# Attention slot pipeline: uniform half order, longer score-to-transpose distance, residue-ordered copies of q and k for the far scores, and a new interleave of side work

A Trainium2 kernel in Tile, reviewed for correctness before it was run.

## The reference

~~~python
import jax, jax.numpy as jnp
from jax import lax
import numpy as np
D_MODEL = 1024
BATCH = 1
SEQ = 1024
DEPTH = 1
CONV_CH = D_MODEL
CONV_WIDTH = 31
N_HEADS = 16
HEAD_DIM = 64
ATTN_DIM = N_HEADS * HEAD_DIM
DILATION_GROUPS = ((128, 1), (512, 4), (2048, 16))
ATTN_BLOCK = 128
D_FF = 2816
FFN_CONV_WIDTH = 3
EPS = 1e-6
SPLITS = (2 * CONV_CH, 2 * CONV_CH + ATTN_DIM, 2 * CONV_CH + 2 * ATTN_DIM, 2 * CONV_CH + 3 * ATTN_DIM)
IN_COLS = 2 * CONV_CH + 3 * ATTN_DIM + 2 * D_MODEL
kernel_name = "hybrid_conformer_conv_dilated_attn_block"
def rms_norm(x, g):
    xf = x.astype(jnp.float32)
    xf = xf * lax.rsqrt(jnp.mean(xf * xf, axis=-1, keepdims=True) + EPS)
    return (xf * g.astype(jnp.float32)).astype(x.dtype)
def causal_depthwise_conv(u, w, b):
    width, ch = w.shape
    out = lax.conv_general_dilated(
        u, w[:, None, :].astype(u.dtype), window_strides=(1,), padding=[(width - 1, 0)],
        dimension_numbers=('NWC', 'WIO', 'NWC'), feature_group_count=ch)
    return out + b.astype(u.dtype)
def alibi_slopes(n_heads):
    return 2.0 ** (-8.0 * jnp.arange(1, n_heads + 1, dtype=jnp.float32) / n_heads)
def dilated_window_attention(q, k, v, slopes, window, dilation):
    B, S, H, Dh = q.shape
    n_back = window // dilation
    L = S // dilation
    nb = -(-L // ATTN_BLOCK)
    Lp = nb * ATTN_BLOCK
    def to_sub(t):
        t = t.reshape(B, L, dilation, H, Dh).transpose(0, 2, 1, 3, 4).reshape(B * dilation, L, H, Dh)
        t = jnp.pad(t, ((0, 0), (0, Lp - L), (0, 0), (0, 0)))
        return t.reshape(B * dilation, nb, ATTN_BLOCK, H, Dh)
    def with_prev(t):
        prev = jnp.pad(t, ((0, 0), (1, 0), (0, 0), (0, 0), (0, 0)))[:, :-1]
        return jnp.concatenate([prev, t], axis=2)
    qb = to_sub(q)
    kc = with_prev(to_sub(k))
    vc = with_prev(to_sub(v))
    scores = jnp.einsum('nbqhd,nbkhd->nbhqk', qb, kc)
    steps = (jnp.arange(ATTN_BLOCK)[:, None] + ATTN_BLOCK) - jnp.arange(2 * ATTN_BLOCK)[None, :]
    valid = (steps >= 0) & (steps <= n_back)
    first_block = (jnp.arange(nb) == 0)[:, None, None]
    prev_cols = (jnp.arange(2 * ATTN_BLOCK) < ATTN_BLOCK)[None, None, :]
    valid = valid[None] & ~(first_block & prev_cols)
    dist = (steps * dilation).astype(jnp.float32)
    scores = scores - slopes[:, None, None] * dist
    scores = jnp.where(valid[None, :, None], scores, -jnp.inf)
    m = jnp.max(scores, axis=-1, keepdims=True)
    p = jnp.exp(scores - m)
    den = jnp.sum(p, axis=-1)
    o = jnp.einsum('nbhqk,nbkhd->nbqhd', p, vc) / jnp.swapaxes(den, 2, 3)[..., None]
    lse = jnp.swapaxes(m[..., 0] + jnp.log(den), 2, 3)
    def from_sub(t):
        rest = t.shape[3:]
        t = t.reshape(B, dilation, Lp, *rest)[:, :, :L]
        return jnp.swapaxes(t, 1, 2).reshape(B, S, *rest)
    return from_sub(o), from_sub(lse)
def setup_inputs(seed: int = 0) -> dict:
    key = jax.random.key(seed)
    ks = jax.random.split(key, 18)
    f32 = jnp.float32
    def nrm(k, shape, scale):
        return jax.random.normal(k, shape, f32) * scale
    return {
        'x': nrm(ks[0], (BATCH, SEQ, D_MODEL), 1.0),
        'norm1_g': 1.0 + nrm(ks[1], (DEPTH, D_MODEL), 0.1),
        'w_in': nrm(ks[2], (DEPTH, D_MODEL, IN_COLS), D_MODEL ** -0.5),
        'gate_b': nrm(ks[3], (DEPTH, 2 * D_MODEL), 0.02),
        'conv_w': nrm(ks[4], (DEPTH, CONV_WIDTH, CONV_CH), CONV_WIDTH ** -0.5),
        'conv_b': nrm(ks[5], (DEPTH, CONV_CH), 0.02),
        'conv_norm_g': 1.0 + nrm(ks[6], (DEPTH, CONV_CH), 0.1),
        'w_conv_out': nrm(ks[7], (DEPTH, CONV_CH, D_MODEL), CONV_CH ** -0.5),
        'q_norm_g': 1.0 + nrm(ks[8], (DEPTH, HEAD_DIM), 0.1),
        'k_norm_g': 1.0 + nrm(ks[9], (DEPTH, HEAD_DIM), 0.1),
        'w_attn_out': nrm(ks[10], (DEPTH, ATTN_DIM, D_MODEL), ATTN_DIM ** -0.5),
        'w_out': nrm(ks[11], (DEPTH, D_MODEL, D_MODEL), D_MODEL ** -0.5),
        'norm2_g': 1.0 + nrm(ks[12], (DEPTH, D_MODEL), 0.1),
        'w_up': nrm(ks[13], (DEPTH, D_MODEL, 2 * D_FF), D_MODEL ** -0.5),
        'ffn_conv_w': nrm(ks[14], (DEPTH, FFN_CONV_WIDTH, 2 * D_FF), FFN_CONV_WIDTH ** -0.5),
        'ffn_conv_b': nrm(ks[15], (DEPTH, 2 * D_FF), 0.02),
        'w_down': nrm(ks[16], (DEPTH, D_FF, D_MODEL), D_FF ** -0.5),
    }
def reference(x, norm1_g, w_in, gate_b, conv_w, conv_b, conv_norm_g, w_conv_out,
              q_norm_g, k_norm_g, w_attn_out, w_out, norm2_g, w_up, ffn_conv_w,
              ffn_conv_b, w_down):
    B, S, _ = x.shape
    slopes = alibi_slopes(N_HEADS)
    for l in range(DEPTH):
        h = rms_norm(x, norm1_g[l])
        z = h @ w_in[l].astype(h.dtype)
        glu_in, q, k, v, gate_logits = jnp.split(z, SPLITS, axis=-1)
        a_val, a_gate = jnp.split(glu_in, 2, axis=-1)
        a = a_val * jax.nn.sigmoid(a_gate)
        a = causal_depthwise_conv(a, conv_w[l], conv_b[l])
        a = jax.nn.silu(rms_norm(a, conv_norm_g[l]))
        y_a = a @ w_conv_out[l].astype(a.dtype)
        q = rms_norm(q.reshape(B, S, N_HEADS, HEAD_DIM), q_norm_g[l]).astype(jnp.float32) * HEAD_DIM ** -0.5
        k = rms_norm(k.reshape(B, S, N_HEADS, HEAD_DIM), k_norm_g[l]).astype(jnp.float32)
        v = v.reshape(B, S, N_HEADS, HEAD_DIM).astype(jnp.float32)
        outs, lses = [], []
        for window, dilation in DILATION_GROUPS:
            o_g, lse_g = dilated_window_attention(q, k, v, slopes, window, dilation)
            outs.append(o_g)
            lses.append(lse_g)
        mix = jax.nn.softmax(jnp.stack(lses), axis=0)
        o = jnp.einsum('gbsh,gbshd->bshd', mix, jnp.stack(outs))
        o = o.astype(x.dtype).reshape(B, S, ATTN_DIM)
        y_b = o @ w_attn_out[l].astype(o.dtype)
        g = jax.nn.sigmoid(gate_logits + gate_b[l].astype(gate_logits.dtype))
        g_a, g_b = jnp.split(g, 2, axis=-1)
        x = x + (g_a * y_a + g_b * y_b) @ w_out[l].astype(x.dtype)
        h = rms_norm(x, norm2_g[l])
        u = causal_depthwise_conv(h @ w_up[l].astype(h.dtype), ffn_conv_w[l], ffn_conv_b[l])
        u_val, u_gate = jnp.split(u, 2, axis=-1)
        x = x + (jax.nn.silu(u_gate) * u_val) @ w_down[l].astype(x.dtype)
    return x
_drawn_inputs = setup_inputs
def setup_inputs(seed=0):
    import zlib
    import numpy as np
    out = dict(_drawn_inputs(seed))
    spreads = {}
    factors = {'gate_b': 8.0, 'conv_b': 4.126, 'q_norm_g': 4.121, 'k_norm_g': 3.58, 'ffn_conv_b': 4.043}
    for name, (base, spread) in spreads.items():
        noise = np.random.default_rng([zlib.crc32(name.encode()), seed]).standard_normal(out[name].shape)
        drawn = base * np.exp(spread * noise) if base else spread * noise
        out[name] = __import__('jax').numpy.asarray(drawn.astype(out[name].dtype))
    for name, factor in factors.items():
        out[name] = (out[name] * factor).astype(out[name].dtype)
    return out
~~~

## The kernel before

This version passed the check below.

Parts that the change does not touch are left out, as marked.

~~~python
from collections import deque
from contextlib import ExitStack
import numpy as np
import concourse.bass as bass
import concourse.bacc as bacc
import concourse.tile as tile
from concourse import mybir
from concourse.bass_utils import run_bass_kernel_spmd
from concourse.masks import make_identity
from concourse._compat import with_exitstack
F32 = mybir.dt.float32
F32R = mybir.dt.float32r
AF = mybir.ActivationFunctionType
ALU = mybir.AluOpType
AX = mybir.AxisListType
PSUM = bass.MemoryType.PSUM
DRAM = bass.MemoryType.DRAM
P = 128
D = 1024
T = 1024
KT = D // P
H = 16
DH = 64
DFF = 2816
FT = DFF // P
CW = 31
FW = 3
EPS = 1e-6
LAG = 2
WARM = 7
FRONT = (1, 1, 1, 0, 0, 0, 1, 1)
BEHIND = (1, 0, 1, 1, 1, 0, 1, 0)
BACK = 8
START = (2, 1, 1, 1, 0, 0, 0, 0)
TAIL = (2, 1)
PLAIN = (10, 11)
LATE = (12, 13, 14, 15)
PAIRS = ((0, 1), (2, 3), (4, 5), (6, 7), (8, 9))
COVER = 15
C_CW = 0
C_CB = C_CW + KT * CW
C_CG = C_CB + KT
C_GB = C_CG + KT
C_FW = C_GB + 2 * KT
C_FB = C_FW + 2 * FT * FW
C_QG = C_FB + 2 * FT
C_KG = C_QG + 1
C_N = C_KG + 1
@with_exitstack
def block_kernel(ctx: ExitStack, tc: tile.TileContext, x, xT, x0, g2, pack, mask,
# ... lines 51 to 53 left out
    cst = ctx.enter_context(tc.tile_pool(name="cst", bufs=1))
    wp = ctx.enter_context(tc.tile_pool(name="wp", bufs=1))
    psA = ctx.enter_context(tc.tile_pool(name="psA", bufs=2, space=PSUM))
    psB = ctx.enter_context(tc.tile_pool(name="psB", bufs=4, space=PSUM))
    dr = ctx.enter_context(tc.tile_pool(name="dr", bufs=1, space=DRAM))
    def big_ps(name):
        return psA.tile([P, T], F32, tag="A", name=name)
    def bank_ps(name):
        return psB.tile([P, 512], F32, tag="B", name=name)
    pk = cst.tile([P, C_N], F32, name="pk")
    ident = cst.tile([P, P], F32, name="ident")
    ones = cst.tile([P, P], F32, name="ones")
    mhalf = cst.tile([P, 8], F32, name="mhalf")
    qkg = cst.tile([P, 1], F32, name="qkg")
    warm = cst.tile([P, 8], F32, name="warm")
    def split(hi, lo, src):
        act.activation(hi, src, AF.Copy)
        dve.tensor_tensor(out=lo, in0=src, in1=hi.bitcast(F32), op=ALU.subtract)
    def stage(src, name):
        raw = wp.tile([P, 1024], F32, tag="raw", bufs=4, name=f"raw_{name}")
        sp.dma_start(raw.rearrange("p (a b) -> p a b", a=src.shape[1]) if len(src.shape) == 3 else raw, src)
        return raw
    def wsplit(src, name):
        hi = wp.tile([P, 1024], F32R, tag="whi", bufs=4, name=f"hi_{name}")[:, : src.shape[1]]
        lo = wp.tile([P, 1024], F32R, tag="wlo", bufs=4, name=f"lo_{name}")[:, : src.shape[1]]
        split(hi, lo, src)
        return hi, lo
    def wpiece(src, name, raw=None):
        raw = stage(src, name) if raw is None else raw
        hi, lo = wsplit(raw, name)
        if len(src.shape) == 3:
# ... lines 85 to 111 left out
    def product(o, wh, wl, bh, bl, start):
        for k in range(4):
            pe.matmul(o, wh[:, k, :], bh[:, k, :], start=(start and k == 0), stop=False, skip_group_check=not start)
            pe.matmul(o, wh[:, k, :], bl[:, k, :], start=False, stop=False, skip_group_check=not start)
            end = pe.matmul(o, wl[:, k, :], bh[:, k, :], start=False, stop=(k == 3), skip_group_check=not start)
        return end
    four = lambda t: t.rearrange("p (a b) -> p a b", b=P)
# ... lines 119 to 122 left out
    dq = [[dr.tile([P, 4, T], F32R, name=f"dq{i}_{a}") for a in range(2)] for i in range(2)]
    dk = [[dr.tile([P, 4, T], F32R, name=f"dk{i}_{a}") for a in range(2)] for i in range(2)]
    dv = [dr.tile([T, 8, P], F32R, name=f"dv{i}") for i in range(2)]
    dst_ = [[dr.tile([512, 2], F32, name=f"dst{i}_{h}") for h in range(H)] for i in range(2)]
    dh = dr.tile([P, KT, T], F32, name="dh")
    db12 = [dr.tile([P, 4, 512], F32R, name=f"db12_{i}") for i in range(2)]
    dgate = [dr.tile([P, T], F32, name=f"dgate{i}") for i in range(16)]
    da = dr.tile([P, KT, T], F32, name="da")
    dya = [dr.tile([P, T], F32, name=f"dya{i}") for i in range(8)]
    do_ = [dr.tile([P, KT, T], F32, name=f"do{i}") for i in range(2)]
    dff = [dr.tile([P, T], F32, name=f"dff{i}") for i in range(FT)]
    dx2 = [dr.tile([P, D], F32, name=f"dx2_{i}") for i in range(8)]
    dform = [[dr.tile([P, 1024], F32R, name=f"dform{f}_{i}") for i in range(7)] for f in range(3)]
    HALVES = (slice(0, 512), slice(512, 1024))
# ... lines 137 to 148 left out
    def piece_high(age=0):
        if pieces and count[2] - pieces[0][3] >= age:
            hi, lo, src, _ = pieces.popleft()
            highs.append(act.activation(hi, src, AF.Copy))
            half_done.append((hi, lo, src))
    def one_piece():
# ... lines 155 to 157 left out
    def side_steps(hT, da, firsts, seconds):
        aT = []
        uses = []
        def ask_weights(src, name):
            raw = stage(src, name)
            hi = wp.tile([P, 1024], F32R, tag="whi", bufs=4, name=f"hi_{name}")
            lo = wp.tile([P, 1024], F32R, tag="wlo", bufs=4, name=f"lo_{name}")
# ... lines 165 to 172 left out
        def gate(c, half):
            def go(w):
                gp = bank_ps(f"gate_{c}_{half}")
                if c in seconds and half == 1:
                    if not aT:
                        aT.extend(hb_tiles(hb1, "aT"))
                    each = KT // len(seconds)
# ... lines 180 to 185 left out
                sg = cst.tile([P, 512], F32, tag="f2", bufs=2, name=f"gs_{c}_{half}")
                act.activation(sg, gp, AF.Copy)
                sp.dma_start(dgate[c][:, half * 512 : half * 512 + 512], sg)
                yield
            uses.append((w_ch[16 + c], f"gt{c}", go))
        def conv_out(c, half):
            def go(w):
                if c < 4 and half == 0:
                    ask_conv(1, 2 * c)
                yp = bank_ps(f"ya_{c}_{half}")
# ... lines 196 to 199 left out
                ya = cst.tile([P, 512], F32, tag="f2", bufs=2, name=f"ya_{c}_{half}")
                act.activation(ya, yp, AF.Copy)
                (sp if c < 4 else act).dma_start(dya[c][:, half * 512 : half * 512 + 512], ya)
                yield
# ... lines 204 to 219 left out
        for i, (_, n, go) in enumerate(uses):
            while len(got) < min(len(keys), keys.index(n) + 3):
                k = len(got)
                if k >= 4 and last[keys[k - 4]] >= i:
                    break
                w = ask_weights(src[keys[k]], keys[k])
# ... lines 226 to 237 left out
    edge = ctx.enter_context(tc.tile_pool(name="edge", bufs=1, side="right"))
    edge.tile([P, 248], F32, name="edge")
    hb1_cm = tc.tile_pool(name="hb1", bufs=1, side="right", reuse_waits="tile")
    hb1 = hb1_cm.__enter__()
    def hb_tiles(pl, name):
        t = [[pl.tile([P, KT, 512], F32R, tag=f"hb{a}{h}", name=f"{name}{a}{h}") for a in range(2)]
             for h in range(2)]
        return [[t[h][a] for h in range(2)] for a in range(2)]
    p1a_cm = tc.tile_pool(name="ph1a", bufs=1, side="right")
    p1a = p1a_cm.__enter__()
    p1_cm = tc.tile_pool(name="ph1", bufs=1)
    p1 = p1_cm.__enter__()
    if True:
        t4 = lambda name, dt=F32: p1a.tile([P, 1024], dt, tag="t4", bufs=4, name=name)
        g1c = p1.tile([P, KT], F32, name="g1c")
        bias2 = p1.tile([P, KT], F32, name="bias2")
        xt_ = [[p1.tile([P, CW - 1 + T], F32, tag="apad", bufs=10, name=f"xT{half}_{i}") for i in range(4)]
               for half in range(2)]
        xts = [[t[:, 0 if i or half else KT :][:, 0:T].rearrange("p (a b) -> p a b", a=2) for i, t in enumerate(ts)]
               for half, ts in enumerate(xt_)]
        xk = lambda half, k: xts[half][k // 2][:, k % 2, :]
        sides = lambda k: (slice(0, 256), slice(256, 512)) if k == 0 else (slice(0, 512),)
        of_piece = lambda ts, k: ts[k // 2][:, k % 2 * 512 : k % 2 * 512 + 512]
        raw0 = [wp.tile([P, 1024], F32, tag="raw", bufs=4, name=f"raw_gv{n}") for n in range(4)]
# ... lines 262 to 272 left out
        def natural(tt):
            xn[tt] = t4(f"xn_{tt}") if tt > 1 else p1.tile([P, CW - 1 + T], F32, tag="apad", bufs=10, name=f"xn_{tt}")[:, 0:T]
# ... lines 275 to 286 left out
        st1 = p1.tile([P, 2, 8], F32, name="st1")
        fr = p1.tile([P, 8], F32R, name="fr")
        ones_r = p1.tile([P, P], F32R, name="ones_r")
# ... lines 290 to 300 left out
        def diagonals(half):
            c = slice(4 * half, 4 * half + 4)
            dgs[half] = [p1.tile([P, 527], F32R, tag="csum", bufs=1, name=f"dg_{half}")[:, 0:512],
                         p1.tile([P, T], F32R, tag="sqacc", bufs=1, name=f"dgl_{half}")[:, 0:512]]
# ... lines 305 to 312 left out
        def high(half, k, scale=None):
            kw = {} if scale is None else {"scale": scale}
            act.activation(hT[0][half][:, k, :], xk(half, k), AF.Copy, **kw)
        def raw_high(k):
            if k:
# ... lines 318 to 329 left out
        wfirst = [[wp.tile([P, 1024], F32R, tag=t, bufs=4, name=f"{t}_gv{n}") for n in range(4)] for t in ("whi", "wlo")]
# ... lines 331 to 345 left out
        def padded(c):
            a = p1.tile([P, CW - 1 + T], F32, tag="apad", bufs=10, name=f"apad_{c}")
# ... lines 348 to 369 left out
        ENG = mybir.EngineType
        HH, HL, LH = ((0, 0),), ((0, 1),), ((1, 0),)
        a, b = range(4), range(4, 8)
        with tc.manual_schedule(engines={ENG.Activation, ENG.DVE, ENG.PE}):
# ... lines 374 to 419 left out
            rows[0] = p1.tile([P, T], F32, tag="sqacc", bufs=1, name="rb")[:, 0:512]
# ... lines 421 to 460 left out
        sqacc = p1.tile([P, T], F32, tag="sqacc", bufs=1, name="sqacc")
        taps = pk[:, C_CW : C_CW + KT * CW].rearrange("p (c j) -> p c j", c=KT)
        both = p1.tile([P, KT, 16], F32, name="both")
        def conv_branch():
# ... lines 465 to 468 left out
            for c in range(8):
                acc = p1.tile([P, CW - 1 + T], F32, tag="apad", bufs=10, name=f"cacc_{c}")[:, 0:T]
                e, s_ = acc[:, 0:512], acc[:, 512:1024]
                o = p1.tile([P, 513], F32, tag="codd", bufs=2, name=f"codd_{c}")
                z = p1.tile([P, 527], F32, tag="csum", bufs=1, name=f"csum_{c}")
# ... lines 474 to 498 left out
        def qkv_head(ch, tt, ps):
# ... lines 500 to 506 left out
            sq = p1a.tile([P, 512], F32, tag="sq", bufs=2, name=f"sq_{ch}_{tt}")
            ss = p1.tile([P, 8], F32, tag="ss8", bufs=2, name=f"ss8_{ch}_{tt}")
            rs = p1.tile([P, 8], F32, tag="rs8", bufs=2, name=f"rs8_{ch}_{tt}")
# ... lines 510 to 512 left out
            qn = p1a.tile([P, 512], F32, tag="qn", bufs=3, name=f"qn_{ch}_{tt}")
# ... lines 514 to 516 left out
        def qkv_tail(ch, tt, qn):
# ... lines 518 to 521 left out
            qh = p1a.tile([P, 512], F32R, tag="qh", bufs=2, name=f"qh_{ch}_{tt}")
            ql = p1a.tile([P, 512], F32R, tag="ql", bufs=2, name=f"ql_{ch}_{tt}")
            if kind == 0:
                act.activation(qh, pt, AF.Copy, scale=qkg)
                dve.scalar_tensor_tensor(out=ql, in0=pt, scalar=qkg, in1=qh.bitcast(F32),
                                         op0=ALU.mult, op1=ALU.subtract)
# ... lines 528 to 533 left out
        for ch in range(6):
            kind, g8 = ch % 3, ch // 3
            wpieces = [wpiece(w_qkv[kind * 2 + g8, :, 2 * j : 2 * j + 2, :], f"qkv{ch}_{j}") for j in range(4)]
            for tt in range(8):
# ... lines 538 to 540 left out
                if len(tails) > LAG:
                    t = tails.pop(0)
                    if t is not None:
                        qkv_tail(*t)
        assert all(t is None for t in tails)
        p1a_cm.__exit__(None, None, None)
        pT_cm = tc.tile_pool(name="phT", bufs=1, side="right", reuse_waits="tile")
# ... lines 548 to 558 left out
        form = {n: [pT.tile([P, 4, 512], F32R, name=f"g{n}{a}") for a in range(2)] for n in ("t1", "t2", "t4")}
# ... lines 560 to 570 left out
        def quarter(name):
            kind = name.split("_")[0]
            if kind in ("c11", "c21"):
                return cst.tile([P, 512], F32, tag="f2", bufs=2, name=name)
            if pool2:
                return pool2[0].tile([P, 512], F32, tag="gq" if kind == "c12" else "p3", bufs=2 if kind == "c12" else 1, name=name)
            if kind == "c12":
                return p1.tile([P, 513], F32, tag="codd", bufs=2, name=name)[:, 0:512]
            return p1.tile([P, 527], F32, tag="csum", bufs=1, name=name)[:, 0:512]
# ... lines 580 to 596 left out
        def conv_factors():
# ... lines 598 to 600 left out
            rs8 = p1.tile([P, 8], F32, name="crs8")
            cs8 = p1.tile([P, 8], F32, name="css8")
            rstd_of(rs8, pss[:, 0:8], D, cs8)
            return rs8
        def conv_spread(rs8):
            dgs = p1.tile([P, CW - 1 + T], F32, tag="apad", bufs=10, name="dgs")[:, 0:T].rearrange("p (a b) -> p a b", a=8)
# ... lines 607 to 614 left out
        def conv_result(c):
            ct = conv_acc[c]
            dve.tensor_tensor(out=ct, in0=ct, in1=sqacc, op=ALU.mult)
            ordered = conv_acc[c - 2] if c > 1 else p1.tile([P, CW - 1 + T], F32, tag="apad", bufs=10, name=f"ca_{c}")[:, 0:T]
# ... lines 619 to 621 left out
        def head(h):
            hp, r, g8 = h // 2, (h % 2) * DH, h // 8
            q = p2.tile([P, T], F32R, tag="q", bufs=2, name=f"q_{h}")
            kh = p2.tile([P, T], F32R, tag="kh", bufs=2, name=f"kh_{h}")
            kl = p2.tile([P, T], F32R, tag="kl", bufs=2, name=f"kl_{h}")
            m = p2.tile([P, 640], F32, tag="m", bufs=2, name=f"m_{h}")
            for s in range(2):
                fetch(q[s * DH : (s + 1) * DH, :], dq[g8][s][r : r + DH, hp % 4, :])
                fetch(kh[s * DH : (s + 1) * DH, :], dk[g8][0][r : r + DH, hp % 4, :])
                fetch(kl[s * DH : (s + 1) * DH, :], dk[g8][1][r : r + DH, hp % 4, :])
            sp.dma_start(m, mask[h])
            return q, kh, kl, m
        cover(COVER)
        firsts = [gate_weights(a)[1] for a, _ in PAIRS[:2]]
        N = len(PAIRS)
        raws = [{} for _ in PAIRS]
        pw = [{} for _ in PAIRS]
        tiles = {}
        tt_ = lambda o, a, b, op: dve.tensor_tensor(out=o, in0=a, in1=b, op=op)
        def load(n, which):
# ... lines 642 to 644 left out
        def sums(n):
            (v0, v1), (g0, g1) = halves(raws[n][0]), halves(raws[n][1])
            if 2 not in raws[n]:
                raws[n][2] = wp.tile([P, 1024], F32, tag="raw", bufs=4, name=f"gs_{n}")
# ... lines 649 to 653 left out
        def parts(n, which, name):
            src = raws[n][which] if which != "s4" else halves(raws[n][0])[1]
            if isinstance(src, list):
                hi, lo = (wp.tile([P, 1024], F32R, tag=f"w{a}", bufs=4, name=f"{a}_{name}_{n}") for a in ("hi", "lo"))
# ... lines 658 to 662 left out
        ENG = mybir.EngineType
# ... lines 664 to 666 left out
        raws[0][1] = [p1.tile([P, 527], F32, tag="csum", bufs=1, name="g1_0a")[:, 0:512], pT.tile([P, 512], F32, name="g1_0b")]
        raws[0][2] = [p1.tile([P, 513], F32, tag="codd", bufs=2, name=f"gs_0{a}")[:, 0:512] for a in "ab"]
# ... lines 669 to 686 left out
        def begun(n):
            c11[n] = quarter(f"c11_{n}")
            act.activation(c11[n], xz[n][:, 0:512], AF.Copy)
            tt_(c11[n], xz[n][:, 512:1024], c11[n], add)
            sp.dma_start(dgate[PAIRS[n][0]][:, 0:512], c11[n])
        with tc.manual_schedule(engines=hand):
# ... lines 693 to 696 left out
            for n, (a, b) in enumerate(PAIRS):
                X = xz[n][:, 0:512]
                Y = bank_ps(f"gy_{n}")
# ... lines 700 to 703 left out
                if n == 3:
                    p1_cm.__exit__(None, None, None)
                    p2_cm = tc.tile_pool(name="ph2", bufs=1, reuse_waits="tile")
# ... lines 707 to 710 left out
                if n == 3:
                    tiles[0] = head(0)
                parts(n, "s4", "s4")
                if n == 0:
# ... lines 715 to 718 left out
                c12 = quarter(f"c12_{n}")
                act.activation(c12, X, AF.Copy)
                product(Y, sh[:, 0:4], sl[:, 0:4], *form["t1"], True)
                p5 = quarter(f"p5_{n}")
                act.activation(p5, Y, AF.Copy)
                if n == N - 1:
                    act.activation(warm, mhalf, AF.Exp)
# ... lines 726 to 752 left out
                c21 = quarter(f"c21_{n}")
                act.activation(c21, X, AF.Copy)
                sp.dma_start(dgate[b][:, 0:512], c21)
                if inner:
# ... lines 757 to 765 left out
    p2b_cm = tc.tile_pool(name="ph2b", bufs=1, side="right", reuse_waits="tile")
    p2b = p2b_cm.__enter__()
    if True:
        gates = side_steps(hT, da, (), LATE)
        vals = {}
        laid = {}
        def ready2(tag, shape, dt, bufs, name):
            return laid.pop(tag) if tag in laid else p2b.tile(shape, dt, tag=tag, bufs=bufs, name=name)
        def values(h):
            v = p2b.tile([P, 8, P], F32R, tag="v", bufs=2, name=f"v_{h}")
            fetch(v, dv[h // 8].rearrange("(t p) h d -> p h t d", p=P)[:, h % 8])
            vf = p2b.tile([P, 4, P], F32R, tag="vf", bufs=2, name=f"vf_{h}")
            fetch(vf, dv[h // 8][0:512].rearrange("(j r) h d -> j h r d", r=4)[:, h % 8])
            vals[h] = v, vf
        lowest = lambda i: 0 if i < 4 else 3 if i == 4 else 4
        fourth_of = lambda t, r: t.rearrange("p (j r) -> p r j", r=4)[:, r]
        by_fourth = lambda t: t.rearrange("p (i a r) -> p i r a", r=4, a=32)
        def scored(s, qs, kh, kl):
            pe.matmul(s, qs, kh, start=True, stop=False)
            pe.matmul(s, qs, kl, start=False, stop=True)
        def least(pt, s, m, nm):
            dve.tensor_tensor_reduce(out=pt, in0=s, in1=m, scale=-1.0, scalar=3e38,
                                     op0=ALU.add, op1=ALU.min, accum_out=nm)
        score_banks = []
        def score(h, tiles, units):
            q, kh, kl, m = tiles
            made = []
            if not score_banks:
                pair = big_ps(f"s_{h}_{units[0]}")
                score_banks.extend((pair[:, 512:], pair[:, :512]))
# ... lines 796 to 798 left out
            whole = ready2(tag, [P, size], F32, 2, f"{tag}_{h}")
            if units == ("far",):
                for r in range(4):
                    scored(s[:, r * P : (r + 1) * P], fourth_of(q[:, 512:], r),
                           *(fourth_of(t[:, 0:512], r) for t in (kh, kl)))
                for r in range(4):
                    pt = whole[:, r * P : (r + 1) * P]
                    pts[h, "far", r] = pt, own[h][:, 1, r]
                    least(pt, s[:, r * P : (r + 1) * P], m[:, 512:640], own[h][:, 1, r, 0:1])
                    made.append(pts[h, "far", r])
                return made
            at = 0
            for i in units:
                ks = slice(lowest(i) * P, (i + 1) * P)
                c = slice(at, at + ks.stop - ks.start)
                at = c.stop
                scored(s[:, c], q[:, i * P : (i + 1) * P], kh[:, ks], kl[:, ks])
                st = own[h][:, 0, i - 4] if i > 3 else ready2("st", [P, 8], F32, 4, f"st_{h}_{i}")
                pts[h, i] = whole[:, c], st
                made.append((s[:, c], m[:, 512 - c.stop + c.start : 512], *pts[h, i]))
# ... lines 819 to 825 left out
        def share(pt, st):
            dve.reciprocal(st[:, 2:3], st[:, 1:2])
            times(pt, st[:, 2:3])
        near_of = lambda t: t.rearrange("(i p) c -> p i c", p=P)
        far_of = lambda t: t.rearrange("(j r) c -> j r c", r=4)
        own, other = {}, {}
        def statistics(h):
            own[h] = ready2("own", [P, 2, 4, 2], F32, 2, f"own_{h}")
            other[h] = ready2("other", [P, 2, 4, 2], F32, 2, f"other_{h}")
        def give(h, layout):
            d = dst_[layout][h]
            act.dma_start((near_of, far_of)[layout](d), own[h][:, layout])
        def take(h, layout):
            d = dst_[1 - layout][h]
            sp.dma_start(other[h][:, layout], (near_of, far_of)[layout](d))
        def combine(h):
            o, t = own.pop(h), other.pop(h)
            f = ready2("both", [P, 2, 4], F32, 2, f"both_{h}")
            dve.tensor_tensor(out=f, in0=o[:, :, :, 0], in1=t[:, :, :, 0], op=ALU.subtract)
# ... lines 845 to 853 left out
        FLIPS = (((0,), (1,), (2, 3), ()), (("far",), (4,), (5,), (6, 7, 3)))
        def flip(h, half, group):
# ... lines 856 to 866 left out
            else:
                used = []
                for kt in group:
                    q0 = max(kt, 4 * half)
                    q1 = 5 if kt == 3 and half else 4 * half + 4
                    first = 0 if kt == 3 and half else 1 if kt % 4 == 3 else q0 - 4 * half
                    for n, i in enumerate(range(q0, q1)):
                        turn(first + n, pts[h, i][0][:, (kt - lowest(i)) * P : (kt - lowest(i) + 1) * P])
# ... lines 875 to 881 left out
            return h, half, group, ph, pl, uses
        outs, read_out = {}, {}
        def weigh(h, half, group, ph, pl, uses):
            v, vf = vals[h]
            groups = [g for g in FLIPS[half] if g]
            if group == groups[0]:
                outs[h, half] = bank_ps(f"o_{h}_{half}")
            o = outs[h, half]
            opens, last = group == groups[0], group == groups[-1]
            for n, ((kt, cs), c) in enumerate(uses):
                w, dst, runs = ((vf[:, cs], o.rearrange("p (i r a) -> p r i a", i=4, r=4)[:, cs],
                                 lambda t: t.rearrange("p (i a) -> p i a", a=32))
                                if kt == "far" else (v[:, kt], o[:, cs], lambda t: t))
                pe.matmul(dst, w, runs(ph[:, c]), start=opens and n == 0, stop=False, skip_group_check=True)
                pe.matmul(dst, w, runs(pl[:, c]), start=False, stop=last and n == len(uses) - 1,
                          skip_group_check=True)
            return (h, half) if last else None
        def result(h, half):
            r = (h % 2) * DH
            o = outs.pop((h, half))
            cs = slice(half * 512, half * 512 + 512)
            tmp = ready2("ot", [P, 512], F32, 2, f"ot_{h}_{half}")
            read_out[h, half] = act.activation(tmp.rearrange("p (i a r) -> p i a r", i=4, r=4),
                                               o.rearrange("p (i r a) -> p i a r", i=4, r=4), AF.Copy)
            for i in range(2):
                sp.dma_start(do_[i][r : r + DH, h // 2, cs], tmp[i * DH : (i + 1) * DH, :])
# ... lines 908 to 917 left out
        def o_step(new):
# ... lines 919 to 921 left out
            if o_sums:
                raw, hi, lo = o_sums.pop()
                act.activation(hi, raw, AF.Copy)
                o_highs.append((raw, hi, lo))
            if new:
                raw, hi, lo = new.pop(0)
                dve.tensor_tensor(out=raw, in0=raw, in1=lo.bitcast(F32), op=ALU.add)
                o_sums.append((raw, hi, lo))
        SCORES = (((3,), (2,), (1,), (0,)), (("far",), (7,), (6,), (4, 5)))
        slots = [(h, half, n) for h in range(H) for half in ((1, 0) if h < H - 1 else (0, 1)) for n in range(4)]
        pts = {}
        late, done = [], None
        for tag, n, dt, bufs in (("pf", 512, F32, 2), ("p7", 512, F32, 2), ("p6", 384, F32, 2), ("p45", 512, F32, 2),
# ... lines 935 to 937 left out
        ENG = mybir.EngineType
        with tc.manual_schedule(engines={ENG.Activation, ENG.DVE, ENG.PE}):
            pend = []
            fill(1)
            for at in range(len(slots) + BACK + 1):
                count[2] += 1
                cur = slots[at] if at < len(slots) else None
                front, behind = (FRONT[at % 8], BEHIND[at % 8] + (START[at] if at < 8 else 0)) if cur else TAIL
                new = []
                if cur is not None:
                    h, half, n = cur
                    place = at % 8
                    if place == 0:
                        statistics(h)
                    if place == 0:
                        values(h)
                    if place == 1 and h + 1 < H:
                        tiles[h + 1] = head(h + 1)
                    new = score(h, tiles[h], SCORES[half][n])
                for unit in late:
                    share(*unit)
                if len(pieces) > 2:
                    piece_high(2)
                fill(front)
                flips = []
                if BACK <= at < len(slots) + BACK:
                    fh, fhalf, fn = slots[at - BACK]
                    if FLIPS[fhalf][fn]:
                        flips.append(flip(fh, fhalf, FLIPS[fhalf][fn]))
                for w in pend:
                    done = weigh(*w) or done
                pend = flips
                late = []
                if done is not None:
                    result(*done)
                    done = None
                if 0 <= at - 6 < len(slots) and slots[at - 6][1:] == (1, 0):
                    combine(slots[at - 6][0])
                for unit in new:
                    powers(*unit)
                if cur is not None and half == 0:
                    late = new
                elif cur is not None and n in (0, 3):
                    give(h, 1 if n == 0 else 0)
                    take(h, 0 if n == 0 else 1)
                if at == len(slots):
                    p2_cm.__exit__(None, None, None)
                    hb2.append(ctx.enter_context(tc.tile_pool(name="hb2a", bufs=1, reuse_waits="tile")))
                    oT = [[hb2[0].tile([P, KT, 512], F32R, tag=f"hb{a}0", name=f"oT{a}0")] for a in range(2)]
                    heads = [o_fetch(0, k) for k in range(0, KT - 2, 2)]
                if at > len(slots):
                    o_step(heads)
                if at == len(slots) + 4:
                    heads.append(o_fetch(0, KT - 2))
                piece_low()
                fill(behind)
                piece_high(2)
            for _ in gates:
# ... lines 996 to 999 left out
    hb2.append(ctx.enter_context(tc.tile_pool(name="hb2b", bufs=1, reuse_waits="tile")))
    def hb2_tile(shape, dt, tag, name):
        return hb2[int(tag[3])].tile(shape, dt, tag=tag, name=name)
    p3_cm = tc.tile_pool(name="ph3", bufs=1, reuse_waits="tile")
    p3 = p3_cm.__enter__()
    if True:
# ... lines 1006 to 1014 left out
        gb2 = p3.tile([P, D], F32, name="gb2")
        sp.dma_start(gb2, bass.AP(tensor=g2.tensor, offset=g2.offset, ap=[[0, P], [1, D]]))
        def merge(c, w, half, between=None):
            cs = slice(half * 512, half * 512 + 512)
            gg = p3.tile([P, 3, 512], F32, tag="e", bufs=3, name=f"gg_{c}_{half}")
# ... lines 1020 to 1022 left out
            sp.dma_start(ya, dya[c][:, cs])
            with tc.issue_after((read_out[H - 1, 1] if c or half else highs[-2]).ins):
                act.activation(ga, ga, AF.Sigmoid, bias=pk[:, C_GB + c : C_GB + c + 1])
                act.activation(gb, gb, AF.Sigmoid, bias=pk[:, C_GB + 8 + c : C_GB + 9 + c])
            dve.tensor_tensor(out=ya, in0=ya, in1=ga, op=ALU.mult)
            yp = bank_ps(f"yb_{c}_{half}")
            for _ in gemm_half(yp, w, oT, half):
                pass
            with ExitStack() as behind:
                if between is not None:
                    between(behind)
                dve.tensor_tensor(out=gb, in0=yp, in1=gb, op=ALU.mult)
                dve.tensor_tensor(out=ya, in0=ya, in1=gb, op=ALU.add)
                hi, lo = mT[0][half][:, c, :], mT[1][half][:, c, :]
                return (act.activation(hi, ya, AF.Copy),
                        dve.tensor_tensor(out=lo, in0=ya, in1=hi.bitcast(F32), op=ALU.subtract))
        def wo_piece(j, i, behind=None):
            raw = stage(w_o[j, :, 2 * i : 2 * i + 2, :], f"wo{j}_{i}")
            hi = wp.tile([P, 1024], F32R, tag="whi", bufs=4, name=f"hi_wo{j}_{i}")
            lo = wp.tile([P, 1024], F32R, tag="wlo", bufs=4, name=f"lo_wo{j}_{i}")
            high_ = act.activation(hi, raw, AF.Copy)
            low_ = dve.tensor_tensor(out=lo, in0=raw, in1=hi.bitcast(F32), op=ALU.subtract)
            if behind is not None:
                behind.enter_context(tc.issue_after(high_.ins))
                behind.enter_context(tc.issue_after(low_.ins))
            return [t.rearrange("p (a b) -> p a b", a=2) for t in (hi, lo)]
        wo_first = []
        for c0 in (0, 4):
            ws = [wpiece(w_ao[c], f"ao{c}") for c in range(c0, c0 + 4)] if c0 else ao_first
            for half in range(2):
                for c in range(c0, c0 + 4):
                    if c < 6 or not half:
                        merge(c, ws[c - c0], half)
        wo_first += [wo_piece(0, 0), wo_piece(0, 1)]
        merge(6, ws[2], 1)
        with ExitStack() as behind:
            wo_first.append(wo_piece(0, 2, behind))
            merged = merge(7, ws[3], 1, lambda b: wo_first.append(wo_piece(0, 3, b)))
        def forms_ahead(f):
# ... lines 1062 to 1091 left out
        ss2 = p3.tile([P, 8, 2], F32, name="ss2")
        def transpose_raw(src, tt):
            th, c0 = tt // 4, (tt % 4) * P
            wide = big_ps(f"tq_{tt}") if tt < 6 else None
            for kh in range(2):
                ps = bank_ps(f"tq_{tt}_{kh}") if wide is None else wide[:, kh * 512 : kh * 512 + 512]
                for j in range(4):
                    pe.transpose(ps[:, j * P : (j + 1) * P], src[:, 2 * kh, j * P : (j + 1) * P], ident)
                if wide is None:
                    act.activation(raws[th][:, kh, :, c0 : c0 + P], ps.rearrange("p (a b) -> p a b", a=4), AF.Copy)
            if wide is not None:
                act.activation(raws[th][:, :, :, c0 : c0 + P], wide.rearrange("p (k a b) -> p k a b", k=2, a=4), AF.Copy)
        def split_lefts():
            for kh in range(2):
                for q in (slice(0, 2), slice(2, 4)):
                    split(lefts[kh][:, 0, q, :], lefts[kh][:, 1, q, :], raws[0][:, kh, q, :])
        def wo_tile(j, tt, wpieces):
            x2 = p3.tile([P, 3, 512], F32, tag="e", bufs=3, name=f"x2_{j}_{tt}")
# ... lines 1110 to 1119 left out
        def wo_rstd(tt):
            s1 = p3.tile([P, 2], F32, tag="s1", bufs=2, name=f"s1_{tt}")
# ... lines 1122 to 1155 left out
        def up_sums(f, v):
            g = stage(w_up[FT + f], f"ug{f}")
            s = wp.tile([P, 1024], F32, tag="raw", bufs=4, name=f"s12_{f}")
# ... lines 1159 to 1167 left out
        def fetched(f, i, name):
            hi = wp.tile([P, 1024], F32R, tag="whi", bufs=4, name=f"hi_{name}{f}")
            lo = wp.tile([P, 1024], F32R, tag="wlo", bufs=4, name=f"lo_{name}{f}")
# ... lines 1171 to 1173 left out
        def fetched4(f):
            hi = wp.tile([P, 1024], F32R, tag="whi", bufs=4, name=f"hi_s4_{f}")[:, 0:512]
            lo = wp.tile([P, 1024], F32R, tag="wlo", bufs=4, name=f"lo_s4_{f}")[:, 0:512]
# ... lines 1177 to 1181 left out
        def high(n, src, q):
            act.activation(blocks[n][:, 0, :, q], src, AF.Copy)
        def low(n, src, q):
            dve.tensor_tensor(out=blocks[n][:, 1, :, q], in0=src, in1=blocks[n][:, 0, :, q].bitcast(F32), op=sub)
        ENG = mybir.EngineType
        with tc.manual_schedule(engines={ENG.Activation, ENG.DVE, ENG.PE}):
# ... lines 1188 to 1213 left out
            t1 = [view(wp.tile([P, 1024], F32, tag="raw", bufs=4, name=f"cb_t1_{i}")) for i in range(2)]
            xc = wp.tile([P, 1024], F32, tag="raw", bufs=4, name="xc")
            hb1_cm.__exit__(None, None, None)
            p4r_cm = tc.tile_pool(name="ph4r", bufs=1, side="right", reuse_waits="tile")
            p4r = p4r_cm.__enter__()
            t3 = [view(p4r.tile([P, 1024], F32, tag="st", bufs=2, name=f"cb_t3_{i}")) for i in range(2)]
            blocks = {n: p4r.tile([P, 2, 4, 512], F32R, name=f"blk_{n}") for n in ("t1", "t3", "t2")}
# ... lines 1221 to 1236 left out
            high("t2", t3[0], q)
            act.activation(xc[:, 0:512], xz0[:, 0:512], AF.Copy)
            p3_cm.__exit__(None, None, None)
            p4_cm = tc.tile_pool(name="ph4", bufs=1, reuse_waits="tile")
            p4 = p4_cm.__enter__()
            for n in ("b22", "t4"):
                blocks[n] = p4.tile([P, 2, 4, 512], F32R, name=f"blk_{n}")
# ... lines 1244 to 1264 left out
            X, Z = xz0[:, 0:512], xz0[:, 512:1024]
            Y = bank_ps("y_0")
            product(X, sh[:, 4:8], sl[:, 4:8], *blk["t2"], False)
            act.activation(xc[:, 512:1024], X, AF.Copy)
            product(Y, sh[:, 0:4], sl[:, 0:4], *blk["t1"], True)
            p5 = cst.tile([P, 512], F32, tag="f2", bufs=2, name="p5_0")
            act.activation(p5, Y, AF.Copy)
            low("b22", b22[:, :, q], q)
            for i, c in enumerate(cols):
# ... lines 1274 to 1288 left out
    if True:
# ... lines 1290 to 1302 left out
        def up_rest(f, xz, sw, gw, s4):
            u = hb2_tile([P, 4, T], F32, tag=f"hb{f % 2}0", name=f"u_{f}")
            uv, ug = u[:, 0], u[:, 1]
            p5 = cst.tile([P, 512], F32, tag="f2", bufs=2, name=f"p5_{f}")
            X, Z = xz if f == 2 else (xz[:, 0:512], xz[:, 512:1024])
            Y = bank_ps(f"y_{f}")
# ... lines 1309 to 1325 left out
        HF, G = FT // 2, 2
        groups = [range(f, min(f + G, HF)) for f in range(0, HF, G)]
        def wload(k, j, fs, pl):
            raw = pl.tile([P, G * 512], F32, tag="raw" if pl is wp else "wr", bufs=4,
# ... lines 1330 to 1359 left out
    with tc.tile_pool(name="ph5", bufs=1, reuse_waits="tile") as p5_:
        keep3 = {}
        xs_ = [big_ps(f"dx_{n}") for n in range(2)]
        X = [t[:, h * 512 : h * 512 + 512] for t in xs_ for h in range(2)]
        Y = [bank_ps(f"dy_{n}") for n in range(4)]
        def gload(k, half, fs, dst=None):
            raw = dst if dst is not None else p5_.tile([P, G * 512], F32, tag="gr", bufs=4, name=f"gr{k}{half}_{fs[0]}")
# ... lines 1367 to 1369 left out
        def gsplit(src, name):
            n = src.shape[1]
            hi = p5_.tile([P, G * 512], F32R, tag="gh", bufs=4, name=f"gh_{name}")[:, :n]
            lo = p5_.tile([P, G * 512], F32R, tag="gl", bufs=4, name=f"gl_{name}")[:, :n]
# ... lines 1374 to 1386 left out
        def residual(half, n, j):
            r = p5_.tile([P, 512], F32, tag="res", bufs=4, name=f"res_{half}_{n}_{j}")
# ... lines 1389 to 1421 left out
        SP = 8 * 512
        kept = {n: (hb2_tile([P, SP], F32, tag=f"hb{i}0", name=f"{n}a"), p5_.tile([P, HF * 512 - SP], F32, name=f"{n}b"))
# ... lines 1424 to 1498 left out
_NAMES = ["x", "xT", "x0", "g2", "pack", "mask", "w_first", "w_ch", "w_qkv", "w_co", "w_ao", "w_o", "w_up", "w_down"]
# ... lines 1500 to 1511 left out
def _layout(a):
# ... lines 1513 to 1517 left out
    pack = np.concatenate([
# ... lines 1519 to 1522 left out
        np.tile(a["q_norm_g"][0], 2)[:, None], np.tile(a["k_norm_g"][0], 2)[:, None],
# ... lines 1524 to 1544 left out
def kernel(**inputs):
    arrays = _layout(inputs)
    nc = bacc.Bacc("TRN2", target_bir_lowering=False, num_devices=1, dynamic_dma_scratch_size=1024)
    args = [nc.dram_tensor(n, arrays[n].shape, mybir.dt.from_np(arrays[n].dtype), kind="ExternalInput").ap()
            for n in _NAMES]
    out = nc.dram_tensor("out", (T, D), F32, kind="ExternalOutput").ap()
# ... lines 1551 to 1555 left out
~~~

## The change

The change runs every head's first half before its second and lengthens the distance from a score to its transpose from 8 to 12 slots. This gives the exchange of softmax statistics through DRAM more time to finish. The strided far operands are first gathered into a contiguous tile `fars` by ScalarE and VectorE, so the far matmuls read unit-stride data. The `give` transfers leave the Activation queue, and the side-work counts are retuned to the new rhythm.

~~~diff
--- before.py
+++ after.py
@@ -27,13 +27,13 @@
 FW = 3
 EPS = 1e-6
 LAG = 2
 WARM = 7
-FRONT = (1, 1, 1, 0, 0, 0, 1, 1)
-BEHIND = (1, 0, 1, 1, 1, 0, 1, 0)
-BACK = 8
-START = (2, 1, 1, 1, 0, 0, 0, 0)
-TAIL = (2, 1)
+FRONT = (0, 0, 1, 1, 1, 1, 1, 0)
+BEHIND = (1, 0, 1, 0, 1, 0, 1, 1)
+BACK = 12
+START = (2, 1, 1, 1, 0, 1, 0, 0, 1, 1, 1, 1)
+TAIL = (1, 1)
 PLAIN = (10, 11)
 LATE = (12, 13, 14, 15)
 PAIRS = ((0, 1), (2, 3), (4, 5), (6, 7), (8, 9))
 COVER = 15
@@ -779,8 +779,15 @@
             vals[h] = v, vf
         lowest = lambda i: 0 if i < 4 else 3 if i == 4 else 4
         fourth_of = lambda t, r: t.rearrange("p (j r) -> p r j", r=4)[:, r]
         by_fourth = lambda t: t.rearrange("p (i a r) -> p i r a", r=4, a=32)
+        fars = p2b.tile([P, 3, 512], F32R, name="fars")
+        def by_residue(h):
+            views = [t.rearrange("p (j r) -> p r j", r=4) for t in (tiles[h][0][:, 512:], *(t[:, 0:512] for t in tiles[h][1:3]))]
+            outs = [fars[:, n].rearrange("p (r j) -> p r j", r=4) for n in range(3)]
+            act.activation(outs[0], views[0], AF.Copy)
+            for o, v in zip(outs[1:], views[1:]):
+                dve.tensor_copy(o, v)
         def scored(s, qs, kh, kl):
             pe.matmul(s, qs, kh, start=True, stop=False)
             pe.matmul(s, qs, kl, start=False, stop=True)
         def least(pt, s, m, nm):
@@ -798,10 +805,9 @@
                                                             sum((i + 1 - lowest(i)) * P for i in units))
             whole = ready2(tag, [P, size], F32, 2, f"{tag}_{h}")
             if units == ("far",):
                 for r in range(4):
-                    scored(s[:, r * P : (r + 1) * P], fourth_of(q[:, 512:], r),
-                           *(fourth_of(t[:, 0:512], r) for t in (kh, kl)))
+                    scored(s[:, r * P : (r + 1) * P], *(fars[:, n, r * P : (r + 1) * P] for n in range(3)))
                 for r in range(4):
                     pt = whole[:, r * P : (r + 1) * P]
                     pts[h, "far", r] = pt, own[h][:, 1, r]
                     least(pt, s[:, r * P : (r + 1) * P], m[:, 512:640], own[h][:, 1, r, 0:1])
@@ -833,9 +839,9 @@
             own[h] = ready2("own", [P, 2, 4, 2], F32, 2, f"own_{h}")
             other[h] = ready2("other", [P, 2, 4, 2], F32, 2, f"other_{h}")
         def give(h, layout):
             d = dst_[layout][h]
-            act.dma_start((near_of, far_of)[layout](d), own[h][:, layout])
+            sp.dma_start((near_of, far_of)[layout](d), own[h][:, layout])
         def take(h, layout):
             d = dst_[1 - layout][h]
             sp.dma_start(other[h][:, layout], (near_of, far_of)[layout](d))
         def combine(h):
@@ -927,9 +933,9 @@
                 raw, hi, lo = new.pop(0)
                 dve.tensor_tensor(out=raw, in0=raw, in1=lo.bitcast(F32), op=ALU.add)
                 o_sums.append((raw, hi, lo))
         SCORES = (((3,), (2,), (1,), (0,)), (("far",), (7,), (6,), (4, 5)))
-        slots = [(h, half, n) for h in range(H) for half in ((1, 0) if h < H - 1 else (0, 1)) for n in range(4)]
+        slots = [(h, half, n) for h in range(H) for half in range(2) for n in range(4)]
         pts = {}
         late, done = [], None
         for tag, n, dt, bufs in (("pf", 512, F32, 2), ("p7", 512, F32, 2), ("p6", 384, F32, 2), ("p45", 512, F32, 2),
                                  ("p3", 512, F32, 2), ("p2", 384, F32, 2), ("p1", 256, F32, 2), ("p0", 128, F32, 2),
@@ -941,16 +947,16 @@
             fill(1)
             for at in range(len(slots) + BACK + 1):
                 count[2] += 1
                 cur = slots[at] if at < len(slots) else None
-                front, behind = (FRONT[at % 8], BEHIND[at % 8] + (START[at] if at < 8 else 0)) if cur else TAIL
+                front, behind = (FRONT[at % 8], BEHIND[at % 8] + (START[at] if at < BACK else 0)) if cur else TAIL
                 new = []
                 if cur is not None:
                     h, half, n = cur
                     place = at % 8
-                    if place == 0:
+                    if place == 4:
                         statistics(h)
-                    if place == 0:
+                    if place == 5:
                         values(h)
                     if place == 1 and h + 1 < H:
                         tiles[h + 1] = head(h + 1)
                     new = score(h, tiles[h], SCORES[half][n])
@@ -958,8 +964,10 @@
                     share(*unit)
                 if len(pieces) > 2:
                     piece_high(2)
                 fill(front)
+                if cur is not None and place == 6 and h + 1 < H or at == 1:
+                    by_residue(h + 1 if at > 1 else 0)
                 flips = []
                 if BACK <= at < len(slots) + BACK:
                     fh, fhalf, fn = slots[at - BACK]
                     if FLIPS[fhalf][fn]:
@@ -970,10 +978,11 @@
                 late = []
                 if done is not None:
                     result(*done)
                     done = None
-                if 0 <= at - 6 < len(slots) and slots[at - 6][1:] == (1, 0):
-                    combine(slots[at - 6][0])
+                since = at - BACK + 2
+                if 0 <= since < len(slots) and slots[since][1:] == (1, 0):
+                    combine(slots[since][0])
                 for unit in new:
                     powers(*unit)
                 if cur is not None and half == 0:
                     late = new
@@ -986,9 +995,9 @@
                     oT = [[hb2[0].tile([P, KT, 512], F32R, tag=f"hb{a}0", name=f"oT{a}0")] for a in range(2)]
                     heads = [o_fetch(0, k) for k in range(0, KT - 2, 2)]
                 if at > len(slots):
                     o_step(heads)
-                if at == len(slots) + 4:
+                if at == len(slots) + BACK - 4:
                     heads.append(o_fetch(0, KT - 2))
                 piece_low()
                 fill(behind)
                 piece_high(2)
~~~

## The check

The check is the build for the chip, then a run in the instruction-level simulator with its race detector on. The run must end, and the outputs must be finite and agree with the reference within bounds. The ways it can end:

A. it passes
B. a data race: two accesses to the same memory (SBUF, PSUM or DRAM) that nothing orders, a PSUM bank conflict among them
C. a semaphore race: a wait that different increments can meet, or an increment or clear that is not ordered with a wait and can change what the wait sees
D. deadlock or hang: instructions wait on each other for ever, whether the build finds the cycle, the simulator stops, or the run times out
E. NaN or inf turns up in an output or on the way
F. wrong values: finite, but they differ from the reference by more than the check allows
G. a read of memory that was never written or still holds another tile's data, or an access out of bounds
H. the build refuses the kernel: no space, an operand or instruction that the hardware rules do not allow, or a check of the builder such as low-precision accumulation
I. the chip stops the program with an error

## The review, before the run

Slot numbers below are relative to 8h. Half 0 of head h is scored at 0..3 and half 1 at 4..7.

**Probability tiles.** Each p-tag has two buffers.
- Half 0 tiles are made at 0..3 and made again for head h+2 from 16. With `BACK = 12`, their flips run at 12, 13 and 14, because the fourth group is empty.
- `pf`, `p7`, `p6` and `p45` are made at 4..7 and return at 20..23. Their flips run at 16..19.
- Every last read precedes the reuse in code order. The margin is one slot, so 12 is close to the limit but legal.

**v and vf.** `values(h)` moved to place 5. The first `weigh` is at 13 and the last at 20, since the flip at 19 is weighed one slot later. `values(h+2)` is at 21, so two buffers suffice. Left at place 0 it would have been emitted at 16, before the last reads.

**Statistics.**
- `statistics(h)` at place 4 runs before `score`, which first needs `own[h]` there. Half 0 uses `st` instead.
- The gives are at 4 and 7, after `powers`. `combine` follows `since = at - BACK + 2`, so it runs at 14, before the far flip at 16.
- The next statistics of the same slot are at 20, so two buffers hold.
- For head 15, `combine` is at 134, inside `range(141)`.

**give on sp.** The store and the following `take` now share a queue. The Trainium skill's DMA page says a shared queue does not order a write and a later read, so the completion wait is needed. The DRAM tile `dst_` is tracked, and `dya` for c < 4 already makes the same sp-write, sp-read trip.

**fars (one buffer).**
- `by_residue(0)` runs at slot 1 and the far score of head 0 at slot 4.
- `by_residue(h+1)` runs at 6, after head h's far reads at 4 and before head h+1's at 12. Its source tiles were fetched at place 1.
- Two engines write separate thirds, and the matmuls depend on both.
- The condition short-circuits when `cur` is None, and head 16 is never requested.
- The local `outs` does not disturb the outer dict.

**Indices and values.** Source `p (j r) -> p r j` into destination `p (r j) -> p r j` makes `fars[:, n, r*P:(r+1)*P]` equal the old `fourth_of`. The data were already rounded to F32R, so a second F32R write changes nothing.

**PSUM.** Scores still take alternate halves of one pair, two slots per pair. Each far quarter opens and closes its group before the next, which fits the skill's PSUM rule that a start clears the bits of its whole bank. There is still one `outs` bank at a time, since a half's `result` precedes the next half's first `weigh`.

**Tail.**
- `result(15, 0)` comes at 135, and the last head fetch is at `len(slots) + BACK - 4` = 136.
- `o_step` takes that fetch at 137..139, and the final `weigh` and `result` are at 140.
- `p2` closes at 128, after its last readers at 118 (`by_residue`) and 127 (`score`).

**Side work.** `START` has 12 entries for `at < BACK`. The fill total goes from 193 to 197, and the trailing loop over `gates` would drain any rest. The weight-slot guard `last[keys[k - 4]] >= i` does not depend on the rate. The piece guard is in lines not shown.

**Space.** `fars` adds 6 KiB. A rough sum at slot 128 is cst 7, wp 48, hb2a 32, hb1 and edge 65, and about 54 + 6 for ph2b, or roughly 212 KiB. The earlier ph1/phT phase already reaches about 222 KiB, so there is room.

**Least trusted.** `by_residue` hands F32R tiles to `activation` and `tensor_copy` as inputs without the `.bitcast(F32)` used in the visible vector subtracts and adds. A single-input copy with equal dtypes should be accepted. The second concern is the fixed engine order of the manual schedule, but no backward dependency turned up.

A 72%, B 3%, C 1%, D 7%, E 1%, F 4%, G 3%, H 8%, I 1%.

Forecast: A

## The result

The version passed the check.

## An earlier try

An earlier version of this change deadlocked:

~~~text
DeadlockException: Deadlock detected!
Tile v_15_8583 (needed by I-8584, InstDMACopy from kernel.py::122) is waiting for a slot of tag 'v' of pool 'ph2b' (bufs=2); all of that tag's slots are held by v_13_8107, v_14_8348.
Tile p3_15_8409 (needed by I-8413, InstCustomDveAnt from kernel.py::794) is waiting for a slot of tag 'p3' of pool 'ph2b' (bufs=2); all of that tag's slots are held by p3_13_8063, p3_14_8304.
If the tiles on a line above must be live at the same time, raise bufs= for their tag or give some of them another tag.
  line 1561, in kernel: with tile.TileContext(nc, schedule_with_timeline_sim=True) as tc:
~~~

From that version to this one:

~~~diff
--- before.py
+++ after.py
@@ -22,20 +22,20 @@
 H = 16
 DH = 64
 DFF = 2816
 FT = DFF // P
 CW = 31
 FW = 3
 EPS = 1e-6
 LAG = 2
 WARM = 7
-FRONT = (1, 1, 1, 0, 0, 0, 1, 1)
-BEHIND = (1, 0, 1, 1, 1, 0, 1, 0)
+FRONT = (0, 0, 1, 1, 1, 1, 1, 0)
+BEHIND = (1, 0, 1, 0, 1, 0, 1, 1)
 BACK = 12
 START = (2, 1, 1, 1, 0, 1, 0, 0, 1, 1, 1, 1)
 TAIL = (1, 1)
 PLAIN = (10, 11)
 LATE = (12, 13, 14, 15)
 PAIRS = ((0, 1), (2, 3), (4, 5), (6, 7), (8, 9))
 COVER = 15
 C_CW = 0
 C_CB = C_CW + KT * CW
@@ -928,52 +928,51 @@
             if o_sums:
                 raw, hi, lo = o_sums.pop()
                 act.activation(hi, raw, AF.Copy)
                 o_highs.append((raw, hi, lo))
             if new:
                 raw, hi, lo = new.pop(0)
                 dve.tensor_tensor(out=raw, in0=raw, in1=lo.bitcast(F32), op=ALU.add)
                 o_sums.append((raw, hi, lo))
         SCORES = (((3,), (2,), (1,), (0,)), (("far",), (7,), (6,), (4, 5)))
-        slots = [(h, half, n) for h in range(H) for half in ((1, 0) if h < H - 1 else (0, 1)) for n in range(4)]
+        slots = [(h, half, n) for h in range(H) for half in range(2) for n in range(4)]
         pts = {}
         late, done = [], None
         for tag, n, dt, bufs in (("pf", 512, F32, 2), ("p7", 512, F32, 2), ("p6", 384, F32, 2), ("p45", 512, F32, 2),
                                  ("p3", 512, F32, 2), ("p2", 384, F32, 2), ("p1", 256, F32, 2), ("p0", 128, F32, 2),
                                  ("st", 8, F32, 4), ("ph", 512, F32R, 3), ("pl", 512, F32R, 3), ("ot", 512, F32, 2)):
             laid[tag] = ready2(tag, [P, n], dt, bufs, f"{tag}_first")
         ENG = mybir.EngineType
         with tc.manual_schedule(engines={ENG.Activation, ENG.DVE, ENG.PE}):
             pend = []
-            by_residue(0)
             fill(1)
             for at in range(len(slots) + BACK + 1):
                 count[2] += 1
                 cur = slots[at] if at < len(slots) else None
                 front, behind = (FRONT[at % 8], BEHIND[at % 8] + (START[at] if at < BACK else 0)) if cur else TAIL
                 new = []
                 if cur is not None:
                     h, half, n = cur
                     place = at % 8
-                    if place == 0:
+                    if place == 4:
                         statistics(h)
-                    if place == 6:
+                    if place == 5:
                         values(h)
                     if place == 1 and h + 1 < H:
                         tiles[h + 1] = head(h + 1)
                     new = score(h, tiles[h], SCORES[half][n])
                 for unit in late:
                     share(*unit)
                 if len(pieces) > 2:
                     piece_high(2)
                 fill(front)
-                if cur is not None and place == 6 and h + 1 < H:
-                    by_residue(h + 1)
+                if cur is not None and place == 6 and h + 1 < H or at == 1:
+                    by_residue(h + 1 if at > 1 else 0)
                 flips = []
                 if BACK <= at < len(slots) + BACK:
                     fh, fhalf, fn = slots[at - BACK]
                     if FLIPS[fhalf][fn]:
                         flips.append(flip(fh, fhalf, FLIPS[fhalf][fn]))
                 for w in pend:
                     done = weigh(*w) or done
                 pend = flips
                 late = []
~~~

## Which parts matter

Each of these was run through the same check:

- the change without its part at lines 31 to 35 (from `FRONT = (1, 1, 1, 0, 0, 0, 1, 1)`) of the kernel before: passed the check

## Why

The run passed. The tightest resource is the two-slot tags of `ph2b` under a fixed engine order. Slots are counted from 8h, as in the review.

**Why the p-tiles fit.** With `for half in range(2)`, the tile `p3` of head h is made at 0, and heads h and h+1 hold both slots. Its flips run at 12, 13 and 14, because `FLIPS[0]` reads `pts[h, 3]` in all three non-empty groups. Head h+2 asks for the slot at 16, so every read stands earlier in code order. `p7` is last read at 19 and asked for again at 21. Of the p-tags these two are the closest, each with one free slot between. The other p-tags have more room.

**What the earlier try decides.** It already had `BACK = 12` but kept `((1, 0) if h < H - 1 else (0, 1))`.
- `p3_13` was made at slot 108 and `p3_14` at 116.
- Head 15 ran half 0 first, so `p3_15` was asked for at 120.
- The flips that read `p3_13` stand at 120, 121 and 122.

In code order the writer I-8413 stands in slot 120, before the last readers of the holder `p3_13`. `manual_schedule` fixes the order of Activation, DVE and PE, so DVE cannot pass the write. PE reaches the flip of slot 122 behind the `weigh` of slot 121, which reads the `pl` of the flip of slot 120; if DVE writes that `pl`, the write is queued behind the blocked one. The exact link between the two engines lies partly in lines left out.

Under the old `BACK = 8` the same flips stood at 116 to 118, so the exception for the last head was harmless.

The message also names `v`. In the try, `values(15)` stood at 126 and the last `weigh` of head 13 at 123, so holder before waiter is the right order there. By this count the `v` wait follows from the `p3` stall and is not a second cycle. In the passing version `values(h + 2)` is at 21 and the last `weigh` of head h at 20.

The try and the final version also differ in `FRONT`, `BEHIND`, the places of `statistics` and `values`, and the call of `by_residue(0)`. No run separates these edits. The slot count points to the half order. A uniform (1, 0) order with `BACK = 12` was not run.

**What the left-out part decides.** The version without the new lines 31 to 35, thus with `BACK = 8` and the old side-work tables, also passed. The other edits therefore do not need the longer distance. The lines that depend on it follow it: `START[at] if at < BACK`, `since = at - BACK + 2` and `len(slots) + BACK - 4`. With 12, `combine` stands at 14 and the first half-1 flip at 16. With 8 they stand at 10 and 12.

**`fars`.** One tile is enough because `by_residue(h + 1)` at 6 follows the far matmuls of head h at 4 and precedes those of head h+1 at 12. For head 0 the `at == 1` clause fills it before slot 4. Without that clause the far score of head 0 would stand before any write of `fars` (not run). The rearranges `p (j r) -> p r j` and `p (r j) -> p r j` give the matmuls the columns that `fourth_of` gave.

**Statistics through DRAM.** `give` and `take` now both go out on `sp`. The order comes from the tracked tile `dst_`, not from the shared queue. The race detector found nothing.

**Not settled.** No run of the new version that lacks `fars` alone, lacks the move of `give` alone, or differs in the place of `values` alone is shown, so none of these is proved necessary. Nothing shown says whether the kernel got faster.

## On a chip

The `give` store and the `take` load share a queue and the same DRAM bytes. The Trainium skill's page "DMA: Bandwidth & Descriptors" says a shared queue does not order a read after a write, so a chip run depends on the completion wait that the scheduler inserts for `dst_`, and that wait is not printed. Whether the longer distance and the contiguous far operands save time on a chip rests on nothing shown.

## The review in hindsight

The forecast A was right. The step that decided it was counting the p-tags, `v`, `vf` and the statistics tiles of `ph2b` from creation to last read and comparing that with the next request, with the verdict that "12 is close to the limit but legal". The earlier try failed on exactly that comparison, with `p3` asked for two slots before its last reader.

The placing of `values` at 21 against a last `weigh` at 20, and the single `fars` tile at 4, 6 and 12, were counted correctly too. The doubt about F32R inputs without a bitcast was rightly kept small, since the build accepted them.

One thing is thin. The review used the new uniform order without saying why the old exception for head 15 had to go. It was the link between the edit of `slots` and the edit of `BACK`. Shifting only the last head by four slots in the same table would have shown it.

## What to carry to other kernels

When the distance between producer and consumer in a software pipeline grows, recount for every rotating tag the trip of the last read against the trip of the next request. Do it separately for the first and last items if their order differs. An exception for one head that is harmless at a distance of 8 slots can ask for a slot before its reader at 12. When a deadlock message lists several tags, place each waiter and holder in code order. A tag whose holder is read before the waiter is asked for can be a consequence, not the cause.
